# Pacing of the VectorE side queue (depthwise-convolution taps) during the seven-product input projections

A Trainium2 kernel in raw Bass, reviewed for correctness before it was run.

## The reference

~~~python
import math
import jax, jax.numpy as jnp
from jax import lax
import numpy as np
D_MODEL = 1024
BATCH = 1
SEQ = 512
DEPTH = 1
CHUNK = 64
N_META = 16
N_HEADS = 8
HEAD_DIM = 64
V_HEAD_DIM = 2 * HEAD_DIM
ATT_QK = N_HEADS * 2 * HEAD_DIM
ATT_V = N_HEADS * V_HEAD_DIM
CONV_CH = D_MODEL
CONV_K = 31
D_FF = 2816
FFN_CONV_K = 3
QB = 128
NEG_INF = -1e30
IN_COLS = 2 * ATT_QK + ATT_V + 2 * CONV_CH + 2 * D_MODEL
def _rms(x, w, eps=1e-6):
    xf = x.astype(jnp.float32)
    y = xf * lax.rsqrt(jnp.mean(xf * xf, axis=-1, keepdims=True) + eps)
    return (y * w.astype(jnp.float32)).astype(x.dtype)
def _layernorm(x, w, b, eps=1e-5):
    xf = x.astype(jnp.float32)
    mu = jnp.mean(xf, axis=-1, keepdims=True)
    xc = xf - mu
    y = xc * lax.rsqrt(jnp.mean(xc * xc, axis=-1, keepdims=True) + eps)
    return (y * w.astype(jnp.float32) + b.astype(jnp.float32)).astype(x.dtype)
def _causal_dwconv(x, w, b):
    k, c = w.shape
    y = lax.conv_general_dilated(
        x, w[:, None, :].astype(x.dtype), window_strides=(1,), padding=[(k - 1, 0)],
        dimension_numbers=('NWC', 'WIO', 'NWC'), feature_group_count=c)
    return y + b.astype(x.dtype)
def _diff_attention(q, k, v, lam, cid):
    b, lp = q.shape[0], q.shape[1]
    nblk = lp // QB
    qf = q.astype(jnp.float32) * (HEAD_DIM ** -0.5)
    kf = k.astype(jnp.float32)
    vf = v.astype(jnp.float32)
    def block(i):
        start = i * QB
        qb = lax.dynamic_slice_in_dim(qf, start, QB, axis=1)
        qc = lax.dynamic_slice_in_dim(cid, start, QB, axis=0)
        s = jnp.einsum('bqhmd,bkhmd->bhmqk', qb, kf)
        mask = cid[None, :] <= qc[:, None]
        p = jax.nn.softmax(jnp.where(mask, s, NEG_INF), axis=-1)
        a = p[:, :, 0] - lam * p[:, :, 1]
        return jnp.einsum('bhqk,bkhe->bqhe', a, vf)
    o = lax.map(block, jnp.arange(nblk))
    return jnp.moveaxis(o, 0, 1).reshape(b, lp, N_HEADS, V_HEAD_DIM)
def first_inputs(seed: int = 0) -> dict:
    key = jax.random.key(seed)
    ks = jax.random.split(key, 24)
    f32 = jnp.float32
    nrm = lambda k, shape, scale: (jax.random.normal(k, shape, f32) * scale)
    gain = lambda k, shape: 1.0 + 0.05 * jax.random.normal(k, shape, f32)
    L = DEPTH
    return {
        "x": nrm(ks[0], (BATCH, SEQ, D_MODEL), 1.0),
        "meta_tokens": nrm(ks[1], (N_META, D_MODEL), 0.5),
        "norm_mix_w": gain(ks[2], (L, D_MODEL)),
        "w_in": nrm(ks[3], (L, D_MODEL, IN_COLS), D_MODEL ** -0.5),
        "lambda_q1": nrm(ks[4], (L, HEAD_DIM), 0.1),
        "lambda_k1": nrm(ks[5], (L, HEAD_DIM), 0.1),
        "lambda_q2": nrm(ks[6], (L, HEAD_DIM), 0.1),
        "lambda_k2": nrm(ks[7], (L, HEAD_DIM), 0.1),
        "subln_w": gain(ks[8], (L, V_HEAD_DIM)),
        "conv_dw_w": nrm(ks[9], (L, CONV_K, CONV_CH), CONV_K ** -0.5),
        "conv_dw_b": nrm(ks[10], (L, CONV_CH), 0.02),
        "conv_ln_w": gain(ks[11], (L, CONV_CH)),
        "conv_ln_b": nrm(ks[12], (L, CONV_CH), 0.02),
        "w_conv_out": nrm(ks[13], (L, CONV_CH, D_MODEL), CONV_CH ** -0.5),
        "w_out": nrm(ks[14], (L, D_MODEL, D_MODEL), D_MODEL ** -0.5),
        "norm_ffn_w": gain(ks[15], (L, D_MODEL)),
        "w_up": nrm(ks[16], (L, D_MODEL, 2 * D_FF), D_MODEL ** -0.5),
        "ffn_dw_w": nrm(ks[17], (L, FFN_CONV_K, 2 * D_FF), FFN_CONV_K ** -0.5),
        "ffn_dw_b": nrm(ks[18], (L, 2 * D_FF), 0.02),
        "w_down": nrm(ks[19], (L, D_FF, D_MODEL), D_FF ** -0.5),
        "norm_final_w": gain(ks[20], (D_MODEL,)),
    }
def first_block(x, meta_tokens, norm_mix_w, w_in, lambda_q1, lambda_k1, lambda_q2, lambda_k2,
              subln_w, conv_dw_w, conv_dw_b, conv_ln_w, conv_ln_b, w_conv_out, w_out,
              norm_ffn_w, w_up, ffn_dw_w, ffn_dw_b, w_down, norm_final_w):
    b, s, d = x.shape
    total = s + N_META
    lp = ((total + QB - 1) // QB) * QB
    meta = jnp.broadcast_to(meta_tokens[None].astype(x.dtype), (b, N_META, d))
    h = jnp.concatenate([meta, x], axis=1)
    h = jnp.pad(h, ((0, 0), (0, lp - total), (0, 0)))
    pos = jnp.arange(lp)
    cid = jnp.where(pos < N_META, 0, (pos - N_META) // CHUNK + 1)
    splits = [ATT_QK, 2 * ATT_QK, 2 * ATT_QK + ATT_V,
              2 * ATT_QK + ATT_V + 2 * CONV_CH, 2 * ATT_QK + ATT_V + 2 * CONV_CH + D_MODEL]
    for l in range(DEPTH):
        lambda_init = 0.8 - 0.6 * math.exp(-0.3 * l)
        n = _rms(h, norm_mix_w[l])
        z = n @ w_in[l]
        q, k, v, glu, g_att, g_conv = jnp.split(z, splits, axis=-1)
        lam = (jnp.exp(jnp.sum(lambda_q1[l].astype(jnp.float32) * lambda_k1[l].astype(jnp.float32)))
               - jnp.exp(jnp.sum(lambda_q2[l].astype(jnp.float32) * lambda_k2[l].astype(jnp.float32)))
               + lambda_init)
        q = q.reshape(b, lp, N_HEADS, 2, HEAD_DIM)
        k = k.reshape(b, lp, N_HEADS, 2, HEAD_DIM)
        v = v.reshape(b, lp, N_HEADS, V_HEAD_DIM)
        o = _diff_attention(q, k, v, lam, cid)
        y_att = (_rms(o, subln_w[l]) * (1.0 - lambda_init)).reshape(b, lp, ATT_V).astype(h.dtype)
        u = glu[..., :CONV_CH] * jax.nn.sigmoid(glu[..., CONV_CH:])
        u = _causal_dwconv(u, conv_dw_w[l], conv_dw_b[l])
        u = jax.nn.silu(_layernorm(u, conv_ln_w[l], conv_ln_b[l]))
        y_conv = u @ w_conv_out[l]
        m = jax.nn.sigmoid(g_att) * y_att + jax.nn.sigmoid(g_conv) * y_conv
        h = h + m @ w_out[l]
        n2 = _rms(h, norm_ffn_w[l])
        up = _causal_dwconv(n2 @ w_up[l], ffn_dw_w[l], ffn_dw_b[l])
        gate, val = jnp.split(up, 2, axis=-1)
        h = h + (jax.nn.silu(gate) * val) @ w_down[l]
    out = _rms(h, norm_final_w)
    return out[:, N_META:N_META + s]
DEPTH_2 = 2
EXPAND = 2
D_MIX = EXPAND * D_MODEL
D_CONV = D_MIX // 2
D_RET = D_MIX - D_CONV
CONV_GROUPS = 8
CONV_K_2 = 3
RET_HEADS = 8
RET_HEAD_DIM = D_RET // RET_HEADS
CHUNK_2 = 128
ROPE_BASE = 10000.0
NORM_EPS = 1e-6
IN_COLS_2 = 4 * D_CONV + 4 * D_RET
def rms_norm(x, g, eps=NORM_EPS):
    xf = x.astype(jnp.float32)
    y = xf * lax.rsqrt(jnp.mean(xf * xf, axis=-1, keepdims=True) + eps)
    return (y * g.astype(jnp.float32)).astype(x.dtype)
def rotary_tables(positions):
    half = RET_HEAD_DIM // 2
    inv_freq = 1.0 / (ROPE_BASE ** (jnp.arange(half, dtype=jnp.float32) / half))
    ang = positions.astype(jnp.float32)[..., None] * inv_freq
    return jnp.cos(ang)[:, :, None, :], jnp.sin(ang)[:, :, None, :]
def apply_rotary(x, cos, sin):
    xf = x.astype(jnp.float32)
    x1, x2 = jnp.split(xf, 2, axis=-1)
    return jnp.concatenate([x1 * cos - x2 * sin, x2 * cos + x1 * sin], axis=-1).astype(x.dtype)
def causal_depthwise_conv(u, w):
    c = u.shape[-1]
    return lax.conv_general_dilated(
        u, w.astype(u.dtype)[:, None, :], window_strides=(1,), padding=[(CONV_K_2 - 1, 0)],
        dimension_numbers=("NWC", "WIO", "NWC"), feature_group_count=c)
def retention_chunkwise(q, k, v, log_gamma):
    b, s, h, dh = q.shape
    n = s // CHUNK_2
    q = q.reshape(b, n, CHUNK_2, h, dh)
    k = k.reshape(b, n, CHUNK_2, h, dh) * (dh ** -0.5)
    v = v.reshape(b, n, CHUNK_2, h, dh)
    idx = jnp.arange(CHUNK_2, dtype=jnp.float32)
    diff = idx[:, None] - idx[None, :]
    causal = diff >= 0
    decay = jnp.where(causal[None], jnp.exp(log_gamma[:, None, None] * jnp.where(causal, diff, 0.0)[None]), 0.0)
    scores = jnp.einsum("bnihd,bnjhd->bnhij", q, k).astype(jnp.float32) * decay
    intra = jnp.einsum("bnhij,bnjhe->bnihe", scores, v.astype(jnp.float32))
    k_w = jnp.exp((CHUNK_2 - 1 - idx)[:, None] * log_gamma[None, :])
    kv = jnp.einsum("bnjhd,bnjhe->nbhde", k.astype(jnp.float32) * k_w[:, :, None],
                    v.astype(jnp.float32))
    chunk_decay = jnp.exp(CHUNK_2 * log_gamma)[None, :, None, None]
    def step(state, kv_n):
        return chunk_decay * state + kv_n, state
    init = jnp.zeros((b, h, dh, dh), jnp.float32)
    _, prev = lax.scan(step, init, kv)
    q_w = jnp.exp((idx + 1.0)[:, None] * log_gamma[None, :])
    cross = jnp.einsum("bnihd,nbhde->bnihe", q.astype(jnp.float32) * q_w[:, :, None], prev)
    return (intra + cross).reshape(b, s, h, dh)
def second_inputs(seed: int = 0) -> dict:
    key = jax.random.key(seed)
    kx, kp, kn1, kw1, kc, kw2, kn2 = jax.random.split(key, 7)
    x = jax.random.normal(kx, (BATCH, SEQ, D_MODEL), jnp.float32)
    offsets = jax.random.randint(kp, (BATCH, 1), 0, 1024, dtype=jnp.int32)
    positions = offsets + jnp.arange(SEQ, dtype=jnp.int32)[None, :]
    pre_norm = 1.0 + 0.05 * jax.random.normal(kn1, (DEPTH_2, D_MODEL), jnp.float32)
    w_in = jax.random.normal(kw1, (DEPTH_2, D_MODEL, IN_COLS_2), jnp.float32) * D_MODEL ** -0.5
    conv_w = jax.random.normal(kc, (DEPTH_2, CONV_K_2, D_CONV), jnp.float32) * CONV_K_2 ** -0.5
    w_out = jax.random.normal(kw2, (DEPTH_2, D_MIX, D_MODEL), jnp.float32) * D_MIX ** -0.5
    post_norm = 1.0 + 0.05 * jax.random.normal(kn2, (DEPTH_2, D_MODEL), jnp.float32)
    return {"x": x, "positions": positions, "pre_norm": pre_norm, "w_in": w_in,
            "conv_w": conv_w, "w_out": w_out, "post_norm": post_norm}
def second_block(x, positions, pre_norm, w_in, conv_w, w_out, post_norm):
    b, s, _ = x.shape
    cos, sin = rotary_tables(positions)
    log_gamma = jnp.log1p(-jnp.exp2(-5.0 - jnp.arange(RET_HEADS, dtype=jnp.float32)))
    cuts = [D_CONV, 2 * D_CONV, 3 * D_CONV, 4 * D_CONV,
            4 * D_CONV + D_RET, 4 * D_CONV + 2 * D_RET, 4 * D_CONV + 3 * D_RET]
    for layer in range(DEPTH_2):
        h = rms_norm(x, pre_norm[layer])
        proj = jnp.einsum("bsd,dp->bsp", h, w_in[layer])
        c_b, c_c, c_x, c_z, r_q, r_k, r_v, r_z = jnp.split(proj, cuts, axis=-1)
        y_conv = c_b * causal_depthwise_conv(c_c * c_x, conv_w[layer])
        y_conv = y_conv * jax.nn.silu(c_z)
        q = apply_rotary(r_q.reshape(b, s, RET_HEADS, RET_HEAD_DIM), cos, sin)
        k = apply_rotary(r_k.reshape(b, s, RET_HEADS, RET_HEAD_DIM), cos, sin)
        v = r_v.reshape(b, s, RET_HEADS, RET_HEAD_DIM)
        ret = retention_chunkwise(q, k, v, log_gamma)
        ret = ret * lax.rsqrt(jnp.mean(ret * ret, axis=-1, keepdims=True) + NORM_EPS)
        y_ret = ret.reshape(b, s, D_RET).astype(h.dtype) * jax.nn.silu(r_z)
        mix = jnp.concatenate([y_conv.astype(h.dtype), y_ret], axis=-1)
        out = jnp.einsum("bse,ed->bsd", mix, w_out[layer])
        x = x + rms_norm(out, post_norm[layer]).astype(x.dtype)
    return x
def setup_inputs(seed=0):
    out = dict(first_inputs(seed))
    for name, value in second_inputs(seed + 1).items():
        if name != "x":
            out[name + "_2"] = value
    return out
def reference(
    x, meta_tokens, norm_mix_w, w_in, lambda_q1, lambda_k1, lambda_q2, lambda_k2, subln_w,
    conv_dw_w, conv_dw_b, conv_ln_w, conv_ln_b, w_conv_out, w_out, norm_ffn_w, w_up, ffn_dw_w,
    ffn_dw_b, w_down, norm_final_w, positions_2, pre_norm_2, w_in_2, conv_w_2, w_out_2,
    post_norm_2,
):
    x = first_block(
        x, meta_tokens, norm_mix_w, w_in, lambda_q1, lambda_k1, lambda_q2, lambda_k2, subln_w,
        conv_dw_w, conv_dw_b, conv_ln_w, conv_ln_b, w_conv_out, w_out, norm_ffn_w, w_up,
        ffn_dw_w, ffn_dw_b, w_down, norm_final_w,
    )
    return second_block(
        x, positions_2, pre_norm_2, w_in_2, conv_w_2, w_out_2, post_norm_2,
    )
_drawn_inputs = setup_inputs
def setup_inputs(seed=0):
    import zlib
    import numpy as np
    out = dict(_drawn_inputs(seed))
    spreads = {}
    factors = {'conv_ln_b': 3.718}
    for name, (base, spread) in spreads.items():
        noise = np.random.default_rng([zlib.crc32(name.encode()), seed]).standard_normal(out[name].shape)
        drawn = base * np.exp(spread * noise) if base else spread * noise
        out[name] = __import__('jax').numpy.asarray(drawn.astype(out[name].dtype))
    for name, factor in factors.items():
        out[name] = (out[name] * factor).astype(out[name].dtype)
    return out
~~~

## The kernel before

This version passed the check below.

Parts that the change does not touch are left out, as marked.

~~~python
import concourse.bass as bass
from concourse import mybir
from contextlib import ExitStack
class Signal:
    def __init__(self, sem, by=1):
        self.sem, self.by = sem, by
        self.n, self.at, self.known = 0, {}, None
    def begin(self):
        self.known, self.at, self.n = self.at, {}, 0
    def up(self, *step):
        self.n += self.by
        if step:
            self.here(*step)
        return self.sem, self.by
    def here(self, *step):
        assert step not in self.at, step
        self.at[step] = self.n
    def now(self):
        return self, self.n
    def __call__(self, *step):
        return self, self.known[step] if self.known is not None else 0
class On:
# ... lines 23 to 50 left out
class Beats:
    def __init__(self):
        self.running = []
    def start(self, steps):
        next(steps)
        self.running.append(steps)
    def tick(self):
        left = []
        for steps in self.running:
# ... lines 60 to 68 left out
):
    F = mybir.dt.float32
    R = mybir.dt.float32r
    I32 = mybir.dt.int32
    ALU = mybir.AluOpType
    ACT = mybir.ActivationFunctionType
    AX = mybir.AxisListType
    D = 1024
    KT = 8
    NM = 16
    T1 = 528
    TQ = 514
    Q0 = 14
    T2 = 512
    NH = 8
    FF = 2816
    NFF = 22
    EPS = 1e-6
    LN_EPS = 1e-5
    LAM_INIT = 0.2
    ctx = ExitStack()
    with ctx:
        BASE = 16512
        LIMIT = 212856
# ... lines 93 to 112 left out
        RAW = [at(f"raw{i}", [128, 2048], F, o_raw + 8192 * i) for i in range(3)]
        WHI = [at(f"whi{i}", [128, 1024], R, o_whi + 4096 * i) for i in range(3)]
        WLO = [at(f"wlo{i}", [128, 1024], R, o_wlo + 4096 * i) for i in range(3)]
# ... lines 116 to 149 left out
        H = at("h", [128, KT, T1], F, o_h)
        NHI = at("nhi", [128, KT, T1], R, o_nhi)
        NLO = at("nlo", [128, KT, T1], R, o_nlo)
        NF = at("nf", [128, KT, T1], F, o_nlo)
        C = at("c", [128, KT, TQ], F, o_c)
        CLO = at("clo", [128, KT, TQ], R, o_c)
        U = at("u", [128, KT, 558], F, o_u)
        M = at("m", [128, KT, TQ], F, o_u)
        MLO = at("mlo", [128, KT, TQ], R, o_u)
        K = at("k", [128, NH, T1], F, o_k)
        MHI = at("mhi", [128, KT, T1], R, o_k)
        V_ = at("v", [128, 5, D], F, o_v)
        Q = at("q", [128, NH, TQ], F, o_q)
        GA = at("ga", [128, NH, TQ], F, o_ga)
        XT = at("xt", [128, 4, D], F, o_k)
        XM = at("xm", [128, D], F, o_ga + 10368)
        JUNK = [at(f"junk{i}", [128, D], F, o_q + 4096 * i) for i in range(2)]
        RV = at("rv", [128, D], F, o_u + 4480)
        FA = at("fa", [128, 128], F, o_u + 4480 + 4096)
        FB = at("fb", [128, 128], F, o_u + 4480 + 4608)
        LAM = at("lam", [128, 4, 64], F, o_ga)
        NX = at("nx0", [128, KT, T1], F, o_v)
        XHI = [at(f"xhi{i}", [128, 4, 264], R, o_v + 4224 * i) for i in range(4)]
        o_xs = (o_ga + 6144, o_q, o_q + 4224, o_ga + 1024)
        XLO, XS = [[at(f"{n}{i}", [128, 4, 264], dt, o) for i, o in enumerate(o_xs)] for n, dt in (("xlo", R), ("xs", F))]
        FM = at("fm", [128, 128], F, o_v + 16384)
        DG = at("dg", [128, 5, 128], F, o_ga + 6144)
        SG = [at(f"sg{i}", [128, T1], F, o_q + 12224 + 2112 * i) for i in range(2)]
        VT = [at(f"vt{i}", [128, T1], F, o_q + 12224 + 2112 * i) for i in range(2)]
        LNS = at("lns", [128, TQ], F, o_ga + 10368)
        SQ = [at(f"sq{i}", [128, TQ], F, o_ga + 10368 + 2080 * (1 + i)) for i in range(2)]
        LNR = rbc[:, 0:TQ]
        TAPS, EARLY_SUM = at("taps", [128, 2, 2, 31], F, o_end + 512), at("early_sum", [128, 2, 2], F, o_end + 1024)
        P0 = [at(f"p0_{i}", [128, T1], F, o_nlo + 2112 * i) for i in range(3)]
        P1 = [at(f"p1_{i}", [128, T1], F, o_nlo + 2112 * (3 + i)) for i in range(2)]
        AT = [at(f"at{i}", [128, 5, 128], F, o_nlo + 2112 * 5 + 2560 * i) for i in range(2)]
        OS = [at(f"os{i}", [128, 128], F, o_end + 512 * i if i < 2 else o_nlo + 15680 + 512 * (i - 2)) for i in range(4)]
        OS += [rbc[:, 128 * i:128 * i + 128] for i in range(4)]
        ps_h = ctx.enter_context(nc.psum_tensor("ps", [128, 4096], F))
        P = ps_h[:, :]
        o_zr = o_t + 1024
        o_cs = o_t + 5120 + 8192 + 8192 + 4096 + 4096 + 4160
        SQF = [at(f"sqf{i}", [128, TQ], F, o_v + 2080 * i) for i in range(2)]
        SUM = at("sum", [128, TQ], F, o_v + 4160)
        SUM2 = at("sum2", [128, TQ], F, o_v + 6240)
        DGF = at("dgf", [128, 5, 128], F, o_v + 8320)
        ZR = [at(f"zr{i}", [128, 516], F, o_zr + 2080 * i) for i in range(5)]
        Y = [at(f"y{i}", [128, T2], F, o_zr + 10400 + 2048 * i) for i in range(5)]
        SHI, SLO, SF = [[at(f"{n}{i}", [128, 4, 258], dt, o_c + 32768 + 8256 * i + o) for i in range(4)]
                        for n, dt, o in (("shi", R, 0), ("slo", R, 4128), ("sf", F, 4128))]
        FAR = at("far", [128, 192], F, o_t)
        COS, SIN = at("cos", [128, T2], F, o_cs), at("sin", [128, T2], F, o_cs + 2048)
        TB = [at(f"tb{i}", [128, T2], F, o_zr + 20640 + 2048 * i) for i in range(4)]
        TI = at("ti", [128, T2], I32, o_zr + 20640 + 2048 * 4)
        AHI = at("ahi", [128, 8, T2], R, o_c)
        ALO = at("alo", [128, 8, T2], R, o_c + 16384)
        AF = at("af", [128, 8, T2], F, o_c + 16384)
        MXH = at("mxh", [128, 16, T2], R, o_c)
        THI = [at(f"thi{i}", [128, 4, 256], R, o_c + 8192 * i) for i in range(4)]
        TLO = [at(f"tlo{i}", [128, 4, 256], R, o_c + 8192 * i + 4096) for i in range(4)]
        TF = [at(f"tf{i}", [128, 4, 256], F, o_c + 8192 * i + 4096) for i in range(4)]
        XW = [at(f"xw{i}", [128, 4, 256], F, o_c + 32768 + 8192 + 4096 * i) for i in range(2)]
        MXL = at("mxl", [128, 16, T2], R, o_c + 32768)
        MXF = at("mxf", [128, 16, T2], F, o_c + 32768)
# ... lines 214 to 221 left out
        OSC, VSC = [at(n, [128, 4, NH], F, o_t + 768 + 128 * i) for i, n in enumerate(("osc", "vsc"))]
        off[0] += 1024
        SW = [temp(f"sw{i}", [128, T2]) for i in range(2)]
        KTK = at("ktk", [128, 3, 128], F, off[0] - 4096)
        STATE = at("state", [128, 3, 128], F, off[0] - 4096 + 1536)
        QR = [temp(f"qr{i}", [128, T2]) for i in range(2)]
        KR = [temp(f"kr{i}", [128, T2]) for i in range(2)]
        VTK = [temp(f"vtk{i}", [128, 4, 128]) for i in range(2)]
        ZT = [at(f"zt{i}", [128, T2], F, off[0] + 2048 * i) for i in range(2)]
        SZ = temp("sz", [128, 4, 256])
        OX = at("ox", [128, KT, T2], F, o_t + 5120)
        SD = temp("sd", [128, 4, 128])
        VTK += [temp("vtk2", [128, 4, 128]), at("vtk3", [128, 4, 128], F, o_c + 65536 - 2048)]
        XA = [temp(f"xa{i}", [128, T2]) for i in range(2)]
        DG2 = at("dg2", [128, 8, 128], F, off[0] - 4096)
        PA = [temp(f"pa{i}", [128, TQ], size=2080) for i in range(2)]
        assert off[0] == o_cs
        R2 = at("r2", [128, T2], F, o_cs + 4096)
        RB = rbc[:, 0:T2]
        SUM3, SUM4 = PA[1][:, 2:TQ], PA[0][:, 2:TQ]
        OUT = at("outs", [128, 4, D], F, o_nlo)
        PBC = at("pbc", [128, D], F, o_nhi)
        RC = ast.rearrange("p a b -> p (a b)")
        JK = ones_d
        CAUSAL = FAR[:, 0:128].unsqueeze(1).to_broadcast([128, 4, 128])
        GROW, FALL = [FAR[:, c:c + 32].rearrange("p (t h) -> p t h", h=NH) for c in (128, 160)]
        SPAN = [slice(0, 258), slice(256, TQ)]
        TWO = [slice(0, 256), slice(256, 512)]
        HALVES = [range(0, 4), range(4, 8)]
        SIZES = [128, 128, 128, 128, 2]
# ... lines 252 to 258 left out
        BY_COL = [(0, KT, 0, 128), (0, KT, 128, 256)]
        BY_K = [(0, 4, 0, 256), (4, 8, 0, 256)]
        SEVEN = [(0, KT, 0, 128, 0), (0, 4, 0, 128, 1), (0, 4, 0, 256, 2), (4, 8, 0, 256, 3)]
# ... lines 262 to 273 left out
        SEVEN_AT = [0, 4, 1, 2]
        GROUPS = [(0, 4), (4, 8), (8, 11)]
        DOWN = [(0, 0), (1, 0), (0, 1), (1, 1), (2, 0), (2, 1), (3, 0), (3, 1)]
        GATES_BY_SEVEN, VALUES_BY_SEVEN = range(4, 11), range(4, 11)
# ... lines 278 to 328 left out
        IN_PLAIN, IN_REST = 12, 28
        BY_GPSIMD = [s for s, (u, box, _) in enumerate(slots) if 3 <= u < IN_REST and (len(box) < 5 or box[4] > (u < 8))]
# ... lines 331 to 345 left out
        class Weights:
# ... lines 347 to 366 left out
            def fill_hi(self, upto):
                while self.halves < min(upto, len(slots)) and self.room(self.halves):
                    self.split_hi()
            def prep(self):
                if self.ready < self.halves:
                    self.split_lo()
# ... lines 373 to 388 left out
        GATES = [("a", f) for f in range(4)] + [("c", f) for f in range(8)] + [("a", f) for f in range(4, 8)]
# ... lines 390 to 394 left out
        IN_SEVENS = [(kind, j) for j in range(1, 4) for kind in ("in_g", "in_u")] + [("in_k", j) for j in range(4)]
        def gates_in(j):
            return [K[:, 6 + c, :] for c in range(2)] if j % 2 else SG
        def in_banks(q):
            return [[0, 1, 2], [3, 4, 5]][IN_SEVENS.index(q) % 2]
        in_turn(3, ("v", 0), *[name for h in range(1, NH) for name in (("v", h), ("turn_v", h - 1))])
        in_turn(3, ("q", 0), ("turn_v", 7), *[("q", h) for h in range(1, NH)])
# ... lines 402 to 413 left out
        ORDER = (1, 2, 0, 3)
        EARLY, QUARTERS = (0, 0, 1, 1), (0, 1, 1, 2)
        conv_left = [(f, q) for f in range(1, KT) for q in range(4)]
        CONV_AT = []
# ... lines 418 to 434 left out
        PN = P[:, 0:2048].rearrange("p (g m c) -> p g m c", g=2, m=2)
# ... lines 436 to 443 left out
        PARTS_X = [(slice(0, 272), (0, 1, 2)), (slice(272, T1), (3, 4))]
        ROWS = [(0, 31, conv_dw_w[0]), (CB, 1, conv_dw_b), (CLNW, 1, conv_ln_w), (CLNB, 1, conv_ln_b),
# ... lines 446 to 448 left out
        BDQ = ones_d[:, 0:32].rearrange("p (h c) -> p h c", h=NH)
        STS, PW, AM, OM, SQM = [ones_d[0:n, a:b] for n, a, b in
                                ((NM, 32, 64), (32, 64, 80), (NM, 80, 96), (128, 96, 112), (128, 112, 128))]
        MB = 6 * 512
        up_order = [f for j in range(11) for f in (2 * j, 2 * j + 1, NFF + 2 * j, NFF + 2 * j + 1)]
        YBUF = {f: n % 5 for n, f in enumerate(up_order)}
# ... lines 455 to 457 left out
        RESCALE = [("scale", f) for f in range(KT)] + [("sum", i) for i in (1, 2, 0, 3)] + [("high", 0), ("high", 1)]
# ... lines 459 to 463 left out
        PI_PARTS = (6.28125, 0.0019378662109375, -2.562999725341797e-06, 3.958120942115784e-09, 1.0253376273028358e-11)
        TABLES = ["float", "angle", "turns", "whole"] + [("less", c) for c in PI_PARTS] + ["bound", "sines", "wait", "square", "cosine"]
        TOKEN_SUMS = [("copy", 0), ("copy", 1), ("negative", 0)] + [("first", n) for n in range(4)] + [("third", 0), ("second", 0)] + \
# ... lines 467 to 470 left out
        ADD_PIECES = {0: ("scores", 0), 3: ("states", 0), 6: ("mix_values", 0), 13: ("turn_back", 0), 15: ("scores", 1),
                      17: ("states", 1), 20: ("mix_values", 1), 27: ("turn_back", 1)}
        R0, R1 = 6, 7
        EARLY_MIX = [(0, 1), (2, 3), (8, 9), (10, 11)]
# ... lines 475 to 494 left out
        def sem(name):
            return ctx.enter_context(nc.semaphore(name))
        T, V, A, G = [Signal(sem(f"{n}_done")) for n in ("tensor", "vector", "scalar", "gpsimd")]
        X_IN = [Signal(sem(f"x_in{i}"), 16) for i in range(5)]
        ROWS_IN, FM_IN, FR_IN, LAM_IN, CST_IN, POS_IN, FAR_IN, PBC_IN = [
            Signal(sem(f"{n}_in"), 16) for n in ("rows", "norm", "ffn_rows", "lambda", "const", "positions", "decay", "post")]
        EARLY_IN = [Signal(sem(f"early_in{i}"), 16) for i in range(2)]
        RAW_IN = [Signal(sem(f"raw_in{i}"), 16) for i in range(3)]
        QUARTER_IN, SUM_IN, THIRD_IN = [[Signal(sem(f"{n}_in{i}"), 16) for i in range(2)] for n in ("quarter", "sum", "third")]
        OUT_SENT = [Signal(sem(f"out_sent{i}"), 16) for i in range(5)]
# ... lines 505 to 526 left out
        def tensor_program(eng):
# ... lines 528 to 692 left out
            emptied([3], A("cf"))
            for q in IN_SEVENS:
                seven(q, in_banks(q), lambda m: None,
                      lambda r, c: (NHI[:, 4 * r:4 * r + 4, 264 * c:264 * c + 264], NLO[:, 4 * r:4 * r + 4, 264 * c:264 * c + 264],
# ... lines 697 to 1193 left out
        def scalar_program(eng):
# ... lines 1195 to 1212 left out
            sd_read = [None]
            def tick(n):
                beats.tick()
                w.prep()
                side.run(n)
            def seven(q, dst, banks, first_free, second_free, hook, width=256, aside=False):
# ... lines 1219 to 1344 left out
            eng.activation(cf, P[:, 1536:1536 + 177], ACT.Copy).then_inc(*A.up("cf"))
            for q in IN_SEVENS:
                kind, j = q
                n = 2 * j
                def hook(m):
                    if q == IN_SEVENS[0] and m < 2:
                        high_sum(2 + m)
                    if kind == "in_u" and m == 0:
                        for c in range(2):
                            gate_sigmoid(j, c)
                    tick(1)
                if kind == "in_g":
                    seven(q, gates_in(j), in_banks(q), *[(V("u", n - 4 + c),) if j > 1 else () for c in range(2)], hook, width=264, aside=True)
                else:
                    seven(q, [U[:, n + c, 30:558] if kind == "in_u" else K[:, n + c, :] for c in range(2)], in_banks(q), (), (), hook, width=264, aside=True)
            def turn_values(h):
                b = 1024 * PAIR["turn_v", h]
# ... lines 1362 to 1585 left out
            def up_seven(f, banks, carry):
                due = bool(begins)
                def hook(m):
                    tick(1)
                    if m in (1, 5):
                        begin(1)
# ... lines 1592 to 1724 left out
            def mix_out():
# ... lines 1726 to 1731 left out
                for i in range(4):
                    w.fill(w.taken + 1)
                    w.taken += 1
                    for k in range(4):
                        if k == 3:
                            w.done()
                        tick(2)
                on.wait_ge(V("one_again"))
                eng.activation(nst[:, 1:2], nst[:, 0:1], ACT.Sqrt).then_inc(*A.up("sqrt_third"))
# ... lines 1741 to 1823 left out
            for l in range(2):
# ... lines 1825 to 1944 left out
                for p in range(4):
# ... lines 1946 to 1950 left out
                    for i, (name, dst) in enumerate((("q", QR), ("k", KR))):
                        if p:
                            def hook(m):
                                tick(2)
                                if m == 1 and carried:
                                    carried.pop()
# ... lines 1957 to 1978 left out
                    for name, ks in (("v", 2), ("z", 4)):
                        if name == "v" and p % 2 or name == "z" and p:
                            continue
                        for k in range(KT):
# ... lines 1983 to 1987 left out
                            for _ in range(4 // ks):
                                tick(3 if p else 1)
                            if (l, p, name, k) == (1, 0, "v", 4):
                                stats(1)
# ... lines 1992 to 1995 left out
                    if p:
                        ret_seven(("z", l, p), ZT, sets[2], [list(vz), list(vz)], lambda m: tick(3))
                        side.run()
                    kt_free = list(sw_free)
# ... lines 2000 to 2007 left out
                    for n, kind in enumerate("xcbz"):
# ... lines 2009 to 2019 left out
                        def hook(m):
                            tick(2)
                            if 7 * n + m in pieces:
                                name, c = pieces[7 * n + m]
# ... lines 2024 to 2052 left out
            for k in range(13):
                for _ in range(4):
                    tick(2)
                w.take()
                if k < 4:
# ... lines 2058 to 2068 left out
        def vector_program(eng):
# ... lines 2070 to 2084 left out
            w = Weights(lambda s: None, low)
            def tick(n):
                beats.tick()
                w.prep()
                side.run(n)
            def rsqrt_steps(step, o, v, a, *after):
# ... lines 2091 to 2152 left out
                    eng.tensor_scalar(DG2[:, base + t, :], ident, r[:, t:t + 1], None, ALU.mult).then_inc(*V.up(*step, t))
            eng.memset(ss[:, 0:5], 1.0).then_inc(*V.up("one"))
            def rms_x(part):
                ts_ = PARTS_X[part][1]
                c = slice(ts_[0], ts_[-1] + 1)
                on.wait_ge(*[A("square_x", t) for t in ts_])
                eng.tensor_scalar(nx[:, c], ss[:, c], 1.0 / D, EPS, ALU.mult, ALU.add).then_inc(*V.up("var_x", part))
                newton(("rms_x", part), rcol[:, c], nx[:, c], na[:, c], A("root_x", part))
                for t in ts_:
                    n = 128 if t else NM
                    on.wait_ge(V("rms_x", part), G("ident"))
                    eng.tensor_scalar(DG[0:n, t, 0:n], ident[0:n, 0:n], rcol[0:n, t:t + 1], None, ALU.mult).then_inc(*V.up("dg", t))
            def scale_x(f, part):
                x = PARTS_X[part][0]
                on.wait_ge(A("rms_x", part), A("wmix"), A("h", f // 2 * 2 if part else f, part))
                eng.scalar_tensor_tensor(NX[:, f, x], H[:, f, x], wmix[:, f:f + 1], rbc[:, x], ALU.mult, ALU.mult).then_inc(*V.up("x", part, f))
            def low_x(f, part):
                x = PARTS_X[part][0]
                on.wait_ge(A("xh", part, f))
                eng.tensor_tensor(NLO[:, f, x], NX[:, f, x], NHI[:, f, x].bitcast(F), ALU.subtract).then_inc(*V.up("xl", part, f))
            xq = [[NX[:, 4 * r:4 * r + 4, 264 * c:264 * c + 264] for c in range(2)] for r in range(2)]
            IN_SUMS = {1: (xq[0][0], xq[0][1], ALU.subtract), 0: (XS[1], xq[1][1], ALU.add), 2: (xq[1][1], xq[0][1], ALU.subtract),
                       3: (XS[0], xq[1][0], ALU.subtract)}
            def token_sum(i):
                a, b, op = IN_SUMS[i]
                after = {1: [("x", p, f) for p in range(2) for f in range(4)], 0: [("in_sum", 1), ("x", 0, 7), ("x", 1, 7)],
                         2: [("x", 1, 7)], 3: [("in_sum", 0)]}[i]
                on.wait_ge(*[V(*step) for step in after])
                eng.tensor_tensor(XS[i], a, b, op).then_inc(*V.up("in_sum", i))
            def low_sum(i):
                on.wait_ge(A("in_high", i))
                if i == 0:
                    eng.scalar_tensor_tensor(XLO[0], XS[0], -1.0, XHI[0].bitcast(F), ALU.mult, ALU.subtract).then_inc(*V.up("in_low", 0))
                else:
                    eng.tensor_tensor(XLO[i], XS[i], XHI[i].bitcast(F), ALU.subtract).then_inc(*V.up("in_low", i))
            rms_x(0)
            w.split_hi()
            w.split_lo()
            w.take(0)
            scale_x(0, 0)
            scale_x(1, 0)
            low_x(0, 0)
            scale_x(2, 0)
            low_x(1, 0)
            w.split_hi()
            scale_x(3, 0)
            low_x(2, 0)
            low_x(3, 0)
            w.split_lo()
            w.take(0)
            rms_x(1)
            scale_x(0, 1)
            for f in range(1, 4):
                scale_x(f, 1)
                low_x(f - 1, 1)
            low_x(3, 1)
            token_sum(1)
            w.split_hi()
            scale_x(4, 0)
            scale_x(5, 0)
            low_x(4, 0)
            w.split_lo()
            w.done()
            w.done()
            scale_x(6, 0)
            low_x(5, 0)
            scale_x(7, 0)
            low_x(6, 0)
            w.split_hi()
            low_x(7, 0)
            w.split_lo()
            w.take(0)
            w.take(0)
            for f in range(4, 8):
                scale_x(f, 1)
                if f > 4:
                    low_x(f - 1, 1)
            low_x(7, 1)
            for i in (0, 2, 3):
                token_sum(i)
            w.fill(5)
            w.done()
            low_sum(0)
            w.fill(6)
            w.done()
            w.fill(7)
            low_sum(1)
            def conv_steps(j):
                fs, early = slice(2 * j, 2 * j + 2), [U[:, 2 * j:2 * j + 2, 14 + e:45 + e] for e in range(2)]
                for tap in range(31):
                    for f in (2 * j, 2 * j + 1):
                        src, c = U[:, f, 16 + tap:16 + tap + T2], cv[:, f, tap:tap + 1]
                        z = bank_dst(6 + f % 2)[0]
                        if tap == 0:
                            on.wait_ge(V("u", f), A("cv"), A("cf"), V("tap", f - 2, 30) if j else V("u", 1))
                            eng.tensor_scalar(z, src, c, cv[:, f, CB:CB + 1], ALU.mult, ALU.add).then_inc(*V.up("tap", f, 0))
                        else:
                            on.wait_ge(V("tap", f, tap - 1))
                            eng.scalar_tensor_tensor(z if tap < 30 else C[:, f, 2:TQ], src, c, z, ALU.mult, ALU.add) \
                                .then_inc(*V.up("tap", f, tap))
                        yield
                for e in range(2):
                    on.wait_ge(V("u", 2 * j + 1), A("cv"), A("cf"), j and V("early", j - 1))
                    eng.tensor_tensor(TAPS[:, :, e, :], early[e], cv[:, fs, 0:31], ALU.mult).then_inc(*V.up("early_taps", j, e))
                yield
                on.wait_ge(V("early_taps", j, 0), V("early_taps", j, 1))
                eng.tensor_reduce(EARLY_SUM, TAPS, AX.X, ALU.add).then_inc(*V.up("early_sum", j))
                yield
                on.wait_ge(V("early_sum", j))
                eng.tensor_tensor(C[:, fs, 0:2], EARLY_SUM, cv[:, fs, CB:CB + 1].to_broadcast([128, 2, 2]), ALU.add) \
                    .then_inc(*V.up("early", j))
                yield
                for f in (2 * j, 2 * j + 1):
                    if f == 1:
                        on.wait_ge(V("tap", 0, 30), V("tap", 1, 30), V("early", 0))
                        eng.tensor_tensor(LNS, C[:, 0, :], C[:, 1, :], ALU.add).then_inc(*V.up("sum", 1))
                    elif f > 1:
                        on.wait_ge(V("sum", f - 1), V("tap", f, 30), V("early", f // 2))
                        eng.tensor_tensor(LNS, LNS, C[:, f, :], ALU.add).then_inc(*V.up("sum", f))
                    yield
            def gated(j):
                for c in range(2):
                    z = U[:, 2 * j + c, 30:558] if j else tile_dst(2 + c, T1)[0]
                    if j:
                        on.wait_ge(*halves_of(("in_u", j), c))
                    else:
                        on.wait_ge(T("first", 1, 0, 7, c), T("first", 1, 1, 7, c))
                    on.wait_ge(A("sg", j, c), G("pad"))
                    eng.tensor_tensor(U[:, 2 * j + c, 30:558], z, gates_in(j)[c], ALU.mult).then_inc(*V.up("u", 2 * j + c))
                side.add(conv_steps(j))
            for q in IN_SEVENS:
                kind, j = q
                dst = {"in_g": gates_in(j), "in_u": [U[:, 2 * j + c, 30:558] for c in range(2)], "in_k": [K[:, 2 * j + c, :] for c in range(2)]}[kind]
                def hook(m):
                    if q != IN_SEVENS[0]:
                        tick(1)
                        return
                    if m < 2:
                        low_sum(2 + m)
                    elif m == 2:
                        gated(0)
                    w.prep()
                seven(q, dst, in_banks(q), hook, width=264, aside=True)
                if kind == "in_u":
                    gated(j)
            for _ in range(2 * NH):
                w.take()
                w.done()
                side.run(8)
            for i in range(2):
                on.wait_ge(LAM_IN("in"))
                eng.tensor_tensor(LAM[:, 2 * i, :], LAM[:, 2 * i, :], LAM[:, 2 * i + 1, :], ALU.mult).then_inc(*V.up())
                on.wait_ge(V.now())
                eng.tensor_reduce(na[:, i:i + 1], LAM[:, 2 * i, :], AX.X, ALU.add).then_inc(*V.up("lambda", i))
            on.wait_ge(A("lambda"))
            eng.tensor_tensor(neglam, nx[:, 1:2], nx[:, 0:1], ALU.subtract).then_inc(*V.up())
            on.wait_ge(V.now())
            eng.tensor_scalar(neglam, neglam, -LAM_INIT, None, ALU.add).then_inc(*V.up("neglam"))
            on.wait_ge(A("cv"), A("cf"))
            eng.tensor_scalar(wsub, cf[:, 176:177], 1.0 - LAM_INIT, None, ALU.mult).then_inc(*V.up("wsub"))
            def ln_centre(fs):
                for f in fs:
                    if f < KT:
                        on.wait_ge(T("mean"), V("tap", f, 30))
                        eng.tensor_tensor(C[:, f, :], C[:, f, :], z3, ALU.subtract).then_inc(*V.up("centre", f))
                    g = f - 1
                    if g == 0:
                        on.wait_ge(A("ln_square", 0))
                        eng.tensor_copy(LNS, SQ[0]).then_inc(*V.up("squares", 0))
                    elif g > 0:
                        on.wait_ge(A("ln_square", g), V("squares", g - 1))
                        eng.tensor_tensor(LNS, LNS, SQ[g % 2], ALU.add).then_inc(*V.up("squares", g))
            def ln_var():
                eng.memset(nx[:, 0:5], 1.0).then_inc(*V.up())
                on.wait_ge(T("var", 4), V.now())
                eng.tensor_scalar(nx[:, 0:4], P[:, 3072:3076], 1.0 / D, LN_EPS, ALU.mult, ALU.add).then_inc(*V.up("var_all"))
                eng.tensor_scalar(nx[0:2, 4:5], P[0:2, 3076:3077], 1.0 / D, LN_EPS, ALU.mult, ALU.add).then_inc(*V.up("var_rest"))
                rsqrt(("ln_rms",), rcol[:, 0:5], nx[:, 0:5], na[:, 0:5], V("var_rest"))
            for i in range(16):
                w.take()
                if i == 12:
                    ln_var()
                w.done()
                side.run(8)
                if i == 9:
                    ln_centre(range(5))
                elif i == 10:
                    ln_centre(range(5, 9))
                elif i == 12:
                    on.wait_ge(T("mean"))
                    eng.memset(ones_d[:, 0:32], 0.0).then_inc(*V.up("mini_zero"))
                    on.wait_ge(V("mini_zero"), A("q", 7))
                    eng.tensor_copy(BDQ[0:64, :, 0:2], Q[0:64, :, 0:2]).then_inc(*V.up("mini_upper"))
                    eng.tensor_copy(BDQ[64:128, :, 2:4], Q[64:128, :, 0:2]).then_inc(*V.up("mini_lower"))
                elif i == 13:
                    for t, n in enumerate(SIZES):
                        on.wait_ge(V("ln_rms"))
                        eng.tensor_scalar(SQ[t // 4][0:n, 128 * (t % 4):128 * (t % 4) + n], ident[0:n, 0:n], rcol[0:n, t:t + 1], None, ALU.mult) \
                            .then_inc(*V.up("ln_dg", t))
                    for f in range(KT):
                        on.wait_ge(A("ln_spread"), V("centre", f))
                        eng.scalar_tensor_tensor(C[:, f, :], C[:, f, :], cv[:, f, CLNW:CLNW + 1], LNR, ALU.mult, ALU.mult) \
                            .then_inc(*V.up("ln_scaled", f))
            def ln_split(fs):
                for f in fs:
                    g = f - 1
                    if g >= 0:
                        on.wait_ge(A("ch", g))
                        eng.tensor_tensor(CLO[:, g, :], C[:, g, :], NHI[:, g, 0:TQ].bitcast(F), ALU.subtract).then_inc(*V.up("cl", g))
            norm = [iter(())]
            def breath():
                for _ in norm[0]:
                    break
            def highest(i):
                h, t, nk = head(i)
                sv, c0, banks = where(i)
                on.wait_ge(T("scores", i, 1, 0 if t < 3 else NM))
                eng.memset(sv[0:64, :, c0 + nk - 64:c0 + nk], -1e30).then_inc(*V.up())
                mask = V.now()
                breath()
                on.wait_ge(mask)
                eng.tensor_reduce(ast[:, i % 8, 0:2], sv[:, :, c0:c0 + nk], AX.X, ALU.max, negate=True).then_inc(*V.up("max", i))
            def combine(i):
                h, t, nk = head(i)
                col = ast[:, i % 8, :]
                on.wait_ge(A("exp", i, 1))
                eng.reciprocal(col[:, 4:6], col[:, 2:4]).then_inc(*V.up())
                t_r = V.now()
                breath()
                on.wait_ge(t_r, V("neglam"))
                eng.scalar_tensor_tensor(col[:, 6:7], col[:, 2:3], neglam, col[:, 5:6], ALU.mult, ALU.mult).then_inc(*V.up())
                t_c = V.now()
                breath()
                on.wait_ge(t_c)
                eng.scalar_tensor_tensor(P0[i % 3][:, 0:nk], P1[i % 2][:, 0:nk], col[:, 6:7], P0[i % 3][:, 0:nk], ALU.mult, ALU.add) \
                    .then_inc(*V.up("a", i))
            def head_norm(h):
                c = slice(4 * (h % 4), 4 * (h % 4) + 4)
                on.wait_ge(*[A("o_squares", step_of(h, t)) for t in range(4)])
                eng.tensor_scalar(nx[:, c], ss[:, c], 1.0 / 128, EPS, ALU.mult, ALU.add).then_inc(*V.up())
                t = V.now()
                yield
                for _ in rsqrt_steps(("rms_o", h), rcol[:, c], nx[:, c], na[:, c], t):
                    yield
            def head_out(h):
                b = SPARE["head", h]
                on.wait_ge(T("head_out", h, 3), V("wsub"), A("gate_a", h))
                eng.scalar_tensor_tensor(GA[:, h, 2:TQ], P[:, 512 * b:512 * b + 512], wsub, GA[:, h, 2:TQ], ALU.mult, ALU.mult) \
                    .then_inc(*V.up("gated", h))
            def head_sum(h):
                on.wait_ge(V("gated", h), V("mini"), V("gated_conv", h, 1), V("gated_conv", h, 3))
                eng.tensor_tensor(M[:, h, :], M[:, h, :], GA[:, h, :], ALU.add).then_inc(*V.up("mixed", h))
            def head_split(h):
                on.wait_ge(A("mh", h))
                eng.tensor_tensor(MLO[:, h, :], M[:, h, :], MHI[:, h, 0:TQ].bitcast(F), ALU.subtract).then_inc(*V.up("ml", h))
            def gated_conv(h, q, b):
                a, n = ((0, 256), (256, 258))[q // 2]
                on.wait_ge(T("conv", h, q if h else b), A("gate_c", h))
                eng.tensor_tensor(M[:, h, a:a + n], P[:, 512 * b:512 * b + n], M[:, h, a:a + n], ALU.mult).then_inc(*V.up("gated_conv", h, q))
            def mini(i):
                if i == 0:
                    on.wait_ge(T("mini_turned"))
                    eng.tensor_reduce(nx[0:32, 0:1], P[0:32, MB + 64:MB + 80], AX.X, ALU.max, negate=True).then_inc(*V.up("mini_max"))
                elif i == 1:
                    on.wait_ge(A("mini_exp"))
                    eng.reciprocal(rcol[0:32, 0:1], na[0:32, 0:1]).then_inc(*V.up())
# ... lines 2419 to 2593 left out
            def up_seven(f, banks, carry):
                due = bool(begins)
                def hook(m):
                    tick(1)
                    if m in (1, 5):
                        begin(1)
# ... lines 2600 to 2802 left out
            def mix_out():
# ... lines 2804 to 2809 left out
                for i in range(4):
                    w.fill(w.taken + 1)
                    w.taken += 1
                    for k in range(4):
                        if k == 3:
                            w.done()
                        tick(2)
                eng.memset(nst[:, 0:1], 1.0).then_inc(*V.up("one_again"))
                for j in range(3):
# ... lines 2819 to 2930 left out
            for l in range(2):
# ... lines 2932 to 3044 left out
                for p in range(4):
# ... lines 3046 to 3049 left out
                    for i, (name, dst) in enumerate((("q", QR), ("k", KR))):
                        if p:
                            def hook(m):
                                tick(2)
                                if m == 1 and carried:
                                    carried.pop()
# ... lines 3056 to 3079 left out
                    for name, ks in (("v", 2), ("z", 4)):
                        if name == "v" and p % 2 or name == "z" and p:
                            continue
                        for k in range(KT):
# ... lines 3084 to 3088 left out
                            for _ in range(4 // ks):
                                tick(3 if p else 1)
                            if (l, p, name, k) == (1, 0, "v", 4):
                                stats(1)
                            if (l, p, name, k) == (0, 0, "v", 3):
                                stats_out(0)
                    if p:
                        seven(("z", l, p), ZT, sets[2], lambda m: tick(3))
                        side.run()
                        side.add(z_scale(p))
# ... lines 3099 to 3101 left out
                    for n, kind in enumerate("xcbz"):
                        if kind == "z" or (l, p, kind) == (1, 0, "c"):
                            side.run()
                        def hook(m):
                            tick(2)
                            if 7 * n + m in pieces:
                                name, c = pieces[7 * n + m]
# ... lines 3109 to 3141 left out
            for k in range(13):
                for _ in range(4):
                    tick(2)
                w.take()
                if k < 4:
# ... lines 3147 to 3297 left out
_INS = ['x', 'meta_tokens', 'norm_mix_w', 'w_in', 'lambda_q1', 'lambda_k1', 'lambda_q2', 'lambda_k2', 'subln_w',
# ... lines 3299 to 3301 left out
_OUTS = [((1, 512, 1024), 'float32')]
def _shape_constants():
# ... lines 3304 to 3312 left out
    small[:, 0] = np.tile(freq.astype(np.float32), 2)
# ... lines 3314 to 3319 left out
def kernel(**inputs):
# ... lines 3321 to 3326 left out
    for name, value in [(n, inputs[n]) for n in _INS] + list(_shape_constants().items()):
        a = _np.ascontiguousarray(value)
        arrays[f"in_{name}_dram"] = a
        args.append(nc.dram_tensor(f"in_{name}_dram", a.shape, _mybir.dt.from_np(a.dtype), kind="ExternalInput").ap())
    for i, (shape, dtype) in enumerate(_OUTS):
        dt = _mybir.dt.from_np(_np.dtype(dtype))
        args.append(nc.dram_tensor(f"out_{i}_dram", shape, dt, kind="ExternalOutput").ap())
# ... lines 3334 to 3337 left out
~~~

## The change

Right after each `in_u` group, VectorE has just done the gate products and is behind with the next group's PSUM work. The change lists the groups that follow an `in_u` group in `BEHIND_GATES`. For the first four of their seven products it only prepares weights with `w.prep()`, where it used to run a full `tick(1)`. The convolution taps queued by `conv_steps` give way there and are made up in later ticks, so TensorE gets its banks back sooner.

~~~diff
--- before.py
+++ after.py
@@ -2279,14 +2279,18 @@
                         on.wait_ge(T("first", 1, 0, 7, c), T("first", 1, 1, 7, c))
                     on.wait_ge(A("sg", j, c), G("pad"))
                     eng.tensor_tensor(U[:, 2 * j + c, 30:558], z, gates_in(j)[c], ALU.mult).then_inc(*V.up("u", 2 * j + c))
                 side.add(conv_steps(j))
+            BEHIND_GATES = [b for a, b in zip(IN_SEVENS, IN_SEVENS[1:]) if a[0] == "in_u"]
             for q in IN_SEVENS:
                 kind, j = q
                 dst = {"in_g": gates_in(j), "in_u": [U[:, 2 * j + c, 30:558] for c in range(2)], "in_k": [K[:, 2 * j + c, :] for c in range(2)]}[kind]
                 def hook(m):
                     if q != IN_SEVENS[0]:
-                        tick(1)
+                        if m < 4 and q in BEHIND_GATES:
+                            w.prep()
+                        else:
+                            tick(1)
                         return
                     if m < 2:
                         low_sum(2 + m)
                     elif m == 2:
~~~

## The check

The check is the build for the chip, then a run in the instruction-level simulator with its race detector on. The run must end, and the outputs must be finite and agree with the reference within bounds. The ways it can end:

A. it passes
B. a data race: two accesses to the same memory (SBUF, PSUM or DRAM) that nothing orders, a PSUM bank conflict among them
C. a semaphore race: a wait that different increments can meet, or an increment or clear that is not ordered with a wait and can change what the wait sees
D. deadlock or hang: instructions wait on each other for ever, whether the build finds the cycle, the simulator stops, or the run times out
E. NaN or inf turns up in an output or on the way
F. wrong values: finite, but they differ from the reference by more than the check allows
G. a read of memory that was never written or still holds another tile's data, or an access out of bounds
H. the build refuses the kernel: no space, an operand or instruction that the hardware rules do not allow, or a check of the builder such as low-precision accumulation
I. the chip stops the program with an error

## The review, before the run

The change touches only VectorE's issue order. `w.prep()` is kept, so weight splitting keeps its pace. What disappears in those slots is `beats.tick()` and `side.run(1)`. The main question is whether the queued convolution still finishes before the code that needs it.

**Slots lost.** `IN_SEVENS` is g1, u1, g2, u2, g3, u3, k0, k1, k2, k3. `BEHIND_GATES` is therefore (`in_g`,2), (`in_g`,3) and (`in_k`,0). Three groups lose four hooks each, which is 12 side steps.

**Steps queued.** One `conv_steps(j)` yields 62 times for taps (31 × 2). It yields three more times for `early_taps`, `early_sum` and `early`, and twice in the closing `sum` loop. That is 67 steps per j and 268 for four j. The last step issues `V.up("sum", 7)`. The queue must run in sequence, because tap 0 for j > 0 waits on `V("tap", f - 2, 30)` of the previous generator.

**Steps available before the first consumer.**
- The first group runs none; its hook returns without a tick.
- The other nine groups ran 9 × 7 = 63 steps. They now run 51.
- `for _ in range(2 * NH)` with `side.run(8)` gives 128.
- `for i in range(16)` has run ten times `side.run(8)`, or 80, when `if i == 9: ln_centre(range(5))` is reached.

The old total is 271 against 268, so the old version just fits. If an exhausted generator costs a step, it fits exactly: 268 + 3 = 271. The new total is 51 + 128 + 80 = 259, nine steps short. Without that extra cost, the steps still queued are taps 29 and 30 of channels 6 and 7, the three early steps of j = 3, `sum 6` and `sum 7`.

**What the shortfall does.** `ln_centre` opens with `on.wait_ge(T("mean"), V("tap", f, 30))`. The mean is TensorE's product over `LNS`, the running sum that is complete only at `V("sum", 7)`. The TensorE wait is in a part not shown, but `LNS` holds all eight channels only then. The waits use counts recorded by step name in a first pass (`self.known[step]`). The wait for `("sum", 7)` therefore follows the increment to its new, later place, so no stale value slips through.

VectorE stops at `T("mean")` with `sum 7` behind that wait in its own stream. The Trainium skill's PSUM page says the VectorE queue is strict FIFO, so nothing overtakes it. TensorE waits for `sum 7`, VectorE waits for the mean, and neither can move. The next `side.run(8)`, at i = 10, is never reached; even then the total would be 267.

**Other suspicions.**
- `q in BEHIND_GATES` compares tuples and the list is built before the loop: safe.
- `U` written by `gated(j)` and read by taps: `V("u", f)` still orders them, and later taps only widen the gap.
- PSUM banks 6 and 7 used by the taps: `in_banks` uses 0 to 5 here, and `V("tap", f - 2, 30)` orders reuse. Later reuse should wait on named steps.
- `beats.tick()` skipped: later hooks of the same group still tick. The body of `seven` with `aside=True` is hidden, so this is a smaller doubt.
- Shapes, dtypes and arithmetic are unchanged; the per-channel accumulation order is the same.
- Semaphore totals are unchanged if every generator finishes; only positions move.

The place that deserves the least trust is `ln_centre(range(5))` at `i == 9`, whose position assumes that the side queue is already empty. The remaining uncertainty is the hidden `side.run` and `seven`. The near-exact old fit of 271 against 268 supports one yield per step and seven hooks per group.

Chances: A 6%, B 2%, C 1%, D 88%, E 0.5%, F 1%, G 0.5%, H 0.5%, I 0.5%.

Forecast: D

## The result

The version deadlocked.

~~~text
DeadlockException: Deadlock detected!
simulate(): machine quiescent with 57 timeline(s) still parked — deadlock:
  core 0 I-14741: parked on SemWait { wait: SyncWait { sync_type: semaphore, id: 100, ant_name: Some("tensor_done"), wait_mode: sem_ge_imm, wait_value: Some(201), wait_reg: None }, receive_overhead_ns: 7 }
  core 0 I-14742: parked on DeviceAcquire { device: Engine { engine: DVE, component: WAIT_STAGE }, role: OTHER, parts: DeviceParts { mask: 65535, mode: 0 } }
  core 0 I-14744: parked on DeviceAcquire { device: Engine { engine: DVE, component: WAIT_STAGE }, role: OTHER, parts: DeviceParts { mask: 65535, mode: 0 } }
  core 0 I-14745: parked on DeviceAcquire { device: Engine { engine: DVE, component: WAIT_STAGE }, role: OTHER, parts: DeviceParts { mask: 65535, mode: 0 } }
  core 0 I-14747: parked on DeviceAcquire { device: Engine { engine: DVE, component: WAIT_STAGE }, role: OTHER, parts: DeviceParts { mask: 65535, mode: 0 } }
  core 0 I-19235: parked on SemWait { wait: SyncWait { sync_type: semaphore, id: 100, ant_name: Some("tensor_done"), wait_mode: sem_ge_imm, wait_value: Some(202), wait_reg: None }, receive_overhead_ns: 8 }
  core 0 I-19237: parked on DeviceAcquire { device: Engine { engine: Activation, component: WAIT_STAGE }, role: OTHER, parts: DeviceParts { mask: 65535, mode: 0 } }
  core 0 I-19239: parked on DeviceAcquire { device: Engine { engine: Activation, component: WAIT_STAGE }, role: OTHER, parts: DeviceParts { mask: 65535, mode: 0 } }
  core 0 I-19241: parked on DeviceAcquire { device: Engine { engine: Activation, component: WAIT_STAGE }, role: OTHER, parts: DeviceParts { mask: 65535, mode: 0 } }
  core 0 I-19243: parked on DeviceAcquire { device: Engine { engine: Activation, component: WAIT_STAGE }, role: OTHER, parts: DeviceParts { mask: 65535, mode: 0 } }
  core 0 I-19245: parked on DeviceAcquire { device: Engine { engine: Activation, component: WAIT_STAGE }, role: OTHER, parts: DeviceParts { mask: 65535, mode: 0 } }
  core 0 I-19247: parked on DeviceAcquire { device: Engine { engine: Activation, component: WAIT_STAGE }, role: OTHER, parts: DeviceParts { mask: 65535, mode: 0 } }
  core 0 I-19249: parked on DeviceAcquire { device: Engine { engine: Activation, component: WAIT_STAGE }, role: OTHER, parts: DeviceParts { mask: 65535, mode: 0 } }
  core 0 I-22346: parked on SemWait { wait: SyncWait { sync_type: semaphore, id: 102, ant_name: Some("scalar_done"), wait_mode: sem_ge_imm, wait_value: Some(225), wait_reg: None }, receive_overhead_ns: 35 }
[cut]
~~~

## The repair

A later version passed the same check. Against the failing version:

~~~diff
--- before.py
+++ after.py
@@ -2280,22 +2280,24 @@
                     on.wait_ge(A("sg", j, c), G("pad"))
                     eng.tensor_tensor(U[:, 2 * j + c, 30:558], z, gates_in(j)[c], ALU.mult).then_inc(*V.up("u", 2 * j + c))
                 side.add(conv_steps(j))
             BEHIND_GATES = [b for a, b in zip(IN_SEVENS, IN_SEVENS[1:]) if a[0] == "in_u"]
             for q in IN_SEVENS:
                 kind, j = q
                 dst = {"in_g": gates_in(j), "in_u": [U[:, 2 * j + c, 30:558] for c in range(2)], "in_k": [K[:, 2 * j + c, :] for c in range(2)]}[kind]
                 def hook(m):
                     if q != IN_SEVENS[0]:
-                        if m < 4 and q in BEHIND_GATES:
+                        if q not in BEHIND_GATES:
+                            tick(1)
+                        elif m < 4:
                             w.prep()
                         else:
-                            tick(1)
+                            tick(m // 2)
                         return
                     if m < 2:
                         low_sum(2 + m)
                     elif m == 2:
                         gated(0)
                     w.prep()
                 seven(q, dst, in_banks(q), hook, width=264, aside=True)
                 if kind == "in_u":
                     gated(j)
~~~

## Why

The fault is the new branch in VectorE's `hook`. For `m < 4` in a `BEHIND_GATES` group it calls `w.prep()` in place of `tick(1)`. `tick` also runs `side.run(n)`, which drives the queued `conv_steps`. Three groups qualify, (`in_g`, 2), (`in_g`, 3) and (`in_k`, 0), so 12 side steps vanish. No later code gives them back before the first point that needs the queue to be finished.

**The budget.**
- One `conv_steps(j)` yields 62 + 3 + 2 = 67 times, so four need 268 steps. The last step issues `V.up("sum", 7)`.
- Before `ln_centre(range(5))` at `i == 9`, the old code offered 9 × 7 = 63 steps from the hooks, 16 × 8 = 128 from the `range(2 * NH)` loop, and 10 × 8 = 80 from the next loop. That makes 271.
- Nothing was wasted on an empty queue. Before `gated(3)` adds the last generator only 5 × 7 = 35 steps have been offered, while the first generator alone holds 67.
- The failing version offers 271 − 12 = 259. At least nine steps are left over, `sum 7` among them.

**The circle, in code order.** On VectorE the waiter comes first: `on.wait_ge(T("mean"), V("tap", f, 30))` inside `ln_centre`, at `i == 9`. The holder, the step that increments for `("sum", 7)`, comes after it. The `side.run(8)` at `i == 10` brings the total only to 267, so it is emitted at `i == 11`. The mean needs the sum over all channels in `LNS`, so TensorE must wait for `sum 7` before it can raise `T("mean")`. VectorE waits for TensorE, and TensorE waits for an instruction behind VectorE's wait.

The message fits. An instruction is parked on `tensor_done` at 201, and four more wait for the DVE's WAIT_STAGE. ScalarE is jammed in the same way beside a wait for `tensor_done` at 202. A further instruction is parked on `scalar_done` at 225.

**The repair.** The line that cures it is `tick(m // 2)`. For m = 4, 5, 6 it runs 2 + 2 + 3 = 7 side steps, where the failing version ran 1 + 1 + 1. Each group is back at seven steps and the total at 271, so `sum 7` is again emitted before the wait for the mean. This removes the circle itself.

The reshaped condition, `if q not in BEHIND_GATES: tick(1)`, behaves as before for the other groups. The `w.prep()` for `m < 4` stays, so deferring the taps is not wrong in itself; failing to make them up is. The repair also calls `beats.tick()` exactly as often as the failing version did, three times per affected group. The skipped beats are therefore not the cause.

**Not settled.** No printed line of the message names `T("mean")`, and TensorE's own wait is neither in the code shown nor in the part of the message before the cut. That value 201 is the mean rests on the step count. Whether an exhausted generator costs a step is also not shown; with that cost the old fit is exact, 271 of 271, and the shortfall is twelve.

## On a chip

It would hang a chip too: the order of each engine's instructions is fixed by the program, and the Trainium skill's PSUM page says VectorE's queue is strict FIFO, so the increment behind the wait could never issue. The skill's page on debugging hangs lists an unsatisfiable set of semaphore waits as a cause of kernel hangs. No chip run is shown.

## The review in hindsight

The forecast was right, and the deciding step was the budget: 268 steps needed against 271 offered before and 259 after, up to the fixed `if i == 9: ln_centre(range(5))`. It then placed `sum 7` behind the wait for the mean in VectorE's own stream, which turns lateness into a circle instead of mere slowness.

It also checked that the next `side.run(8)` reaches only 267, so the conclusion did not hang on one trip more or less. The repair bears the count out, because its `tick(m // 2)` restores exactly seven steps per group, and this also supports the inference of seven hooks per group.

The doubt left open over `beats.tick()` is now closed: the repair runs no more beats than the failing version. TensorE's wait on the running sum was inferred from `LNS`, and the review said so.

## What to carry to other kernels

When a change skips or postpones steps of a cooperative side queue, count the steps queued and the steps offered up to the first fixed place that depends on the queue being drained. If that place waits for another engine, and that engine needs one of the leftover steps, which now come after the wait in the waiting engine's own in-order stream, the result is a deadlock and not just a delay. When steps are deferred, check that enough of them are made up before that place, as the repair does, and that no earlier wait needs one of them.
